# A change to a kernel

A Trainium2 kernel in Tile for eight cores. Each change is traced through the code before it is run; then its result is given, and at the end why.

## The inputs

From the reference program:

~~~python
D_MODEL = 1024
BATCH = 1
SEQ = 256
DEPTH = 1
N_ATTN_HEADS = 8
HEAD_DIM = 64
ATTN_WIDTH = N_ATTN_HEADS * HEAD_DIM
ROT_DIM = HEAD_DIM // 4
ROPE_THETA = 500000.0
MOBA_BLOCK = 256
MOBA_TOP_K = 3
Q_CHUNK = 64
SSM_WIDTH = D_MODEL // 2
SSM_GROUP = 16
N_SSM_GROUPS = SSM_WIDTH // SSM_GROUP
SSM_STATE = 64
DT_MIN = 1e-3
DT_MAX = 1e-1
D_FF = 2816
CONV_WIDTH = 3
IN_WIDTH = 3 * ATTN_WIDTH + SSM_WIDTH + 2 * D_MODEL
LN_EPS = 1e-5
DEEPNORM_ALPHA = (2.0 * DEPTH) ** 0.25
DEEPNORM_BETA = (8.0 * DEPTH) ** -0.25
NEG_INF = -1e30
kernel_name = 'moba_s5_gated_hybrid_deepnorm_block'
~~~

The reference program's inputs, by name, type and shape, before any split over the cores:

~~~text
x: bfloat16 [1, 256, 1024]
w_in: bfloat16 [1, 1024, 4096]
w_attn_proj: bfloat16 [1, 512, 1024]
ssm_a_re: bfloat16 [1, 32, 64]
ssm_a_im: bfloat16 [1, 32, 64]
ssm_log_dt: bfloat16 [1, 32]
ssm_b_re: bfloat16 [1, 32, 64, 16]
ssm_b_im: bfloat16 [1, 32, 64, 16]
ssm_c_re: bfloat16 [1, 32, 16, 64]
ssm_c_im: bfloat16 [1, 32, 16, 64]
ssm_d: bfloat16 [1, 32, 16]
w_glu: bfloat16 [1, 512, 512]
w_ssm_proj: bfloat16 [1, 512, 1024]
w_out: bfloat16 [1, 1024, 1024]
ln1_g: bfloat16 [1, 1024]
ln1_b: bfloat16 [1, 1024]
w_up: bfloat16 [1, 1024, 5632]
conv_w: bfloat16 [1, 3, 5632]
conv_b: bfloat16 [1, 5632]
w_down: bfloat16 [1, 2816, 1024]
ln2_g: bfloat16 [1, 1024]
ln2_b: bfloat16 [1, 1024]
~~~

## The kernel

This version passes the check below.

~~~python
import contextlib
import math
import ml_dtypes
import numpy as np
from concourse import bass, mybir
AX = ("core_a", "core_b", "hbm")
BF = mybir.dt.bfloat16
F32 = mybir.dt.float32
I32 = mybir.dt.int32
ACT = mybir.ActivationFunctionType
ALU = mybir.AluOpType
XAX = mybir.AxisListType.X
GROUPS = [list(range(8))]
ALPHA = 2.0 ** 0.25
EPS = 1e-5
L = 4
NCH = 256 // L
NKV = L + 1 + NCH
PIECES = [(0, 8), (8, 8), (16, 6)]
TWO_PI = 2.0 * math.pi
PI_SAFE = 3.1415925
C_COS, C_SIN = 0, 64
NCF = 128
def input_shard_spec():
    return {
        "w_attn_proj": (None, None, AX),
        "w_ssm_proj": (None, None, AX),
        "w_out": (None, None, AX),
        "w_down": (None, None, AX),
        "ssm_a_re": (None, AX, None),
        "ssm_a_im": (None, AX, None),
        "ssm_log_dt": (None, AX),
        "ssm_b_re": (None, AX, None, None),
        "ssm_b_im": (None, AX, None, None),
        "ssm_c_re": (None, AX, None, None),
        "ssm_c_im": (None, AX, None, None),
        "ssm_d": (None, AX, None),
    }
def _const_tables():
    cf = np.zeros((128, NCF), np.float32)
    inv = 500000.0 ** (-np.arange(0, 16, 2, dtype=np.float32) / np.float32(16))
    ang = np.arange(256, dtype=np.float32)[:, None] * inv[None, :].astype(np.float32)
    cs = np.concatenate([np.cos(ang), np.cos(ang)], axis=1)
    sn = np.concatenate([np.sin(ang), np.sin(ang)], axis=1)
    cf[:, C_COS:C_COS + 64] = cs.reshape(2, 128, 1, 16).repeat(2, 2).transpose(1, 0, 2, 3).reshape(128, 64)
    cf[:, C_SIN:C_SIN + 64] = sn.reshape(2, 128, 1, 16).repeat(2, 2).transpose(1, 0, 2, 3).reshape(128, 64)
    cb = np.zeros((128, 512), np.float32)
    cb[:, 0:128] = np.eye(128)
    cb[:, 128:256] = np.where(np.arange(128)[None, :] > np.arange(128)[:, None], -1e30, 0.0)
    hi = np.float32(ml_dtypes.bfloat16(ALPHA))
    cb[:, 256:384] = np.eye(128) * hi
    cb[:, 384:512] = np.eye(128) * np.float32(ml_dtypes.bfloat16(ALPHA - hi))
    return cf, cb.astype(ml_dtypes.bfloat16)
def kernel(tc, ins, outs):
    nc = tc.nc
    V, S, G, T, SP = nc.vector, nc.scalar, nc.gpsimd, nc.tensor, nc.sync
    cf_np, cb_np = _const_tables()
    cf_d = nc.inline_tensor(cf_np, name="const_f32")
    cb_d = nc.inline_tensor(cb_np, name="const_bf16")
    ENG = mybir.EngineType
    with (
        tc.manual_schedule(engines={ENG.PE, ENG.DVE, ENG.Activation, ENG.Pool, ENG.SP}),
        tc.sbuf_pool(name="sb", bufs=1) as P,
        tc.psum_pool(name="pt", bufs=2) as PT,
        tc.psum_pool(name="pm", bufs=6) as PM,
        contextlib.ExitStack() as comm,
    ):
        def sb(name, shape, dt=BF):
            return P.tile(shape, dt, name=name, tag=name)
        def ptr(name, shape):
            return PT.tile(shape, BF, name=name, tag="pt")
        def pmm(name, shape=(128, 512)):
            return PM.tile(list(shape), F32, name=name, tag="pm")
        P4 = "R (p j) f -> S (R p) j f"
        PT2 = "R p f -> S p R f"
        yg = sb("yg", [128, 2, 4, 128])
        ag = sb("ag", [128, 4, 256])
        wsg = sb("wsg", [128, 8, 8], F32)
        mg = sb("mg", [128, 2, 8, 128])
        rr = sb("rr", [128, 2, 8, 128])
        sg = sb("sg", [128, 8, 2], F32)
        acts = [sb("ac%d" % t, [128, J, 256]) for t, (j0, J) in enumerate(PIECES[:2])]
        ac2 = [sb("ac2%d" % a, [128, PIECES[2][1], 128]) for a in range(2)]
        sg2 = sb("sg2", [128, 8, 4], F32)
        rr2 = sb("rr2", [128, 2, 8, 128])
        gathered = [yg, ag, wsg, mg, rr, sg, *acts, *ac2, sg2, rr2]
        def exchange(parts, behind=(), between=None):
            sent = [send(*p) for p in parts]
            for tile_ in behind:
                G.memset(tile_, 0.0)
            for n, x in enumerate(sent):
                take(x)
                if n == 0 and between is not None:
                    between()
        ones = sb("ones", [128, 512])
        V.memset(ones[:], 1.0)
        epst = sb("epst", [128, 1], F32)
        V.memset(epst[:], EPS)
        stp = sb("stp", [128, 3, NCH], F32)
        for i, v in enumerate((1.0, 4.0, 1.0)):
            V.memset(stp[:, i, :], float(L) if i == 1 else v)
        kv = sb("kv", [128, NKV], F32)
        V.tensor_tensor_scan(kv[:, 0:L + 1], stp[:, 0, 0:L + 1], stp[:, 2, 0:L + 1], -1.0, ALU.mult, ALU.add)
        V.tensor_tensor_scan(kv[:, L + 1:], stp[:, 0, :], stp[:, 1, :], -float(L), ALU.mult, ALU.add)
        warm = sb("warm", [1, 8], F32)
        xs = sb("xs", [128, 2, 1024])
        ldt = sb("ldt", [128, 2])
        are = sb("are", [128, 2])
        aim = sb("aim", [128, 2])
        bre = sb("bre", [128, 2, 2, 16])
        cri = sb("cri", [64, 2, 64])
        dsk = sb("dsk", [64, 1])
        cb = sb("cb", [128, 512])
        cf = sb("cf", [128, NCF], F32)
        SP.dma_start(out=xs[:, 0, :], in_=ins["x"][0][0:128, :])
        SP.dma_start(out=are[:], in_=ins["ssm_a_re"][0].flatten().rearrange("(t q) -> q t", q=128))
        SP.dma_start(out=xs[:, 1, :], in_=ins["x"][0][128:256, :])
        ldv = ins["ssm_log_dt"][0].rearrange("(t g) -> g t", g=2)
        S.dma_start(out=ldt[0:64, :], in_=ldv[0].partition_broadcast(64))
        S.dma_start(out=cb[:, 0:128], in_=cb_d[:, 0:128])
        S.activation(warm[:, 0:1], ones[0:1, 0:1], ACT.Exp)
        for c, nm in enumerate(("ssm_b_re", "ssm_b_im")):
            S.dma_start(out=bre[:, c], in_=ins[nm][0].rearrange("(t g) p h -> (g p) t h", g=2))
        G.dma_start(out=aim[:], in_=ins["ssm_a_im"][0].flatten().rearrange("(t q) -> q t", q=128))
        G.dma_start(out=ldt[64:128, :], in_=ldv[1].partition_broadcast(64))
        cc = comm.enter_context(tc.collective(replica_groups=GROUPS, shared_outs=[t_[:] for t_ in gathered], sems=16))
        slots = iter(cc.sems)
        def send(out, in_, pat):
            slot = next(slots)
            sizes = {"sizes": {"p": 16}} if pat is P4 else {}
            inc = cc.remote_dma_broadcast_einops(out, in_, remote_sem=slot, repeat=pat, **sizes)
            return slot, inc, out
        def take(sent):
            slot, inc, out = sent
            cc.wait_inc(slot, inc, acquire=[out])
        for c, nm in enumerate(("ssm_c_re", "ssm_c_im")):
            G.dma_start(out=cri[:, c], in_=ins[nm][0].rearrange("g h p -> (g h) p"))
        G.dma_start(out=cf[:], in_=cf_d[:, :])
        G.dma_start(out=dsk[:], in_=ins["ssm_d"][0].rearrange("g h -> (g h)").unsqueeze(1))
        G.dma_start(out=cb[:, 128:512], in_=cb_d[:, 128:512])
        kT = sb("kT", [64, L + 1, 64])
        V.memset(kT[:, 0, :], 0.0)
        wbd = sb("wbd", [128, 2, 2, L, 64])
        cpbd = sb("cpbd", [128, 2, 2, L + 1, 64])
        for w in (wbd, cpbd):
            V.memset(w[:].rearrange("p a b c d -> p (a b c d)").bitcast(F32), 0.0)
        cri2 = sb("cri2", [64, 2, 2, 64])
        G.tensor_copy(cri2[:], cri[:].unsqueeze(2).to_broadcast([64, 2, 2, 64]))
        lnb = sb("lnb", [128, 8])
        lbp = sb("lbp", [128, 8, 32])
        G.memset(lbp[:], 0.0)
        cw = sb("cw", [128, 3, 8], F32)
        V.memset(cw[:], 0.0)
        gbs = sb("gbs", [128, 2, 384])
        G.memset(gbs[:, :, 352:384], 0.0)
        gb_bc = sb("gb_bc", [128, 2, 1024])
        ub = sb("ub", [128, 3, 2, 258])
        pid = SP.partition_id()
        w_in = ins["w_in"][0]
        wqkv = sb("wqkv", [128, 8, 3, 64])
        wu = sb("wu", [128, 8, 64])
        def load_win(dst, col, n):
            SP.dma_start(out=dst, in_=w_in[:, bass.ds(pid * n + col, n)].rearrange("(q j) n -> q j n", j=8))
        load_win(wqkv[:, :, 0, :], 0, 64)
        load_win(wqkv[:, :, 1, :], 512, 64)
        load_win(wu[:], 1536, 64)
        load_win(wqkv[:, :, 2, :], 1024, 64)
        wg = sb("wg", [128, 8, 2, 128])
        for i in range(2):
            load_win(wg[:, :, i, :], 2048 + 1024 * i, 128)
        lnc = sb("lnc", [128, 1])
        cwr = sb("cwr", [8, 352])
        rows = sb("rows", [128, 2, 128])
        SP.dma_start(out=lnc[:], in_=ins["ln1_g"][0][bass.ds(pid * 128, 128)].unsqueeze(1))
        SP.dma_start(out=lnb[:], in_=ins["ln1_b"][0].rearrange("(q j) -> q j", j=8))
        for i in range(2):
            SP.dma_start(out=cwr[3 * i:3 * i + 3, :], in_=ins["conv_w"][0][:, bass.ds(pid * 352 + 2816 * i, 352)])
            SP.dma_start(out=cwr[6 + i:7 + i, :], in_=ins["conv_b"][:, bass.ds(pid * 352 + 2816 * i, 352)])
        wa = sb("wa", [128, 4, 128])
        SP.dma_start(out=wa[:], in_=ins["w_attn_proj"][0].rearrange("(q j) n -> q j n", j=4))
        wglu = sb("wglu", [128, 4, 512])
        SP.dma_start(out=wglu[:], in_=ins["w_glu"][0].rearrange("(q j) n -> q j n", j=4))
        ws = sb("ws", [128, 4, 128])
        SP.dma_start(out=ws[:], in_=ins["w_ssm_proj"][0].rearrange("(q j) n -> q j n", j=4))
        xo = sb("xo", [128, 2, 128])
        SP.dma_start(out=xo[:], in_=ins["x"][0][:, bass.ds(pid * 128, 128)].rearrange("(a p) n -> p a n", p=128))
        wout = sb("wout", [128, 8, 128])
        SP.dma_start(out=wout[:], in_=ins["w_out"][0].rearrange("(q j) n -> q j n", j=8))
        wup = sb("wup", [128, 8, 2, 352])
        def load_up(i, h):
            rows_ = slice(2 * h, 2 * h + 2)
            G.memset(wup[0:1, 2 * h:2 * h + 1, i, 0:1], 0.0)
            SP.dma_start(
                out=wup[:, rows_, i, :],
                in_=ins["w_up"][0][:, bass.ds(pid * 352 + 2816 * i, 352)].rearrange("(q j) n -> q j n", j=8)[:, rows_, :],
            )
        wdn = [sb("wdn%d" % t, [128, J, 128]) for t, (j0, J) in enumerate(PIECES)]
        wdv = ins["w_down"][0].rearrange("(r f) n -> r f n", r=8)
        ident = cb[:, 0:128]
        mask = cb[:, 128:256]
        cosv = cf[:, C_COS:C_COS + 64].rearrange("p (a i r) -> p a i r", a=2, i=2)
        sinv = cf[:, C_SIN:C_SIN + 64].rearrange("p (a i r) -> p a i r", a=2, i=2)
        pf = pmm("pf")
        def keep_clock(n):
            for _ in range(n):
                T.matmul(pf[:], lhsT=ones[:, 0:128], rhs=ones[:], start=True, stop=True)
        keep_clock(9)
        dt_t = sb("dt_t", [128, 2], F32)
        S.activation(dt_t[:], ldt[:], ACT.Exp)
        den = sb("den", [128, 4, 2], F32)
        th = sb("th", [128, 2], F32)
        ar = sb("ar", [128, 2], F32)
        V.tensor_mul(ar[:], are[:], dt_t[:])
        V.tensor_mul(th[:], aim[:], dt_t[:])
        magk = sb("magk", [128, 2, L + 1], F32)
        V.tensor_mul(magk[:], kv[:, 0:L + 1].unsqueeze(1).to_broadcast([128, 2, L + 1]), ar[:].unsqueeze(2).to_broadcast([128, 2, L + 1]))
        angt = sb("angt", [128, 2, NKV], F32)
        V.tensor_mul(angt[:], kv.unsqueeze(1).to_broadcast([128, 2, NKV]), th[:].unsqueeze(2).to_broadcast([128, 2, NKV]))
        mag = sb("mag", [128, 2, L + 1], F32)
        S.activation(mag[:], magk[:], ACT.Exp)
        S.activation(warm[:, 1:2], mag[0:1, 0, 0:1], ACT.Sin)
        d0 = sb("d0", [128, 2, 2, NCH], F32)
        for c in range(2):
            G.tensor_copy(d0[:, c], mag[:, :, L:L + 1].to_broadcast([128, 2, NCH]))
        G.memset(d0[:, :, :, 0:1], 0.0)
        qi = sb("qi", [128, 2, NKV], I32)
        V.tensor_scalar(qi[:], angt[:], 1.0 / TWO_PI, None, ALU.mult)
        V.tensor_mul(den[:, 0], are[:], are[:])
        V.tensor_mul(den[:, 1], aim[:], aim[:])
        sarg = sb("sarg", [128, 2, 2, NKV], F32)
        rr0 = sb("rr0", [128, 2, NKV], F32)
        V.scalar_tensor_tensor(rr0[:], qi[:], -TWO_PI, angt[:], ALU.mult, ALU.add)
        V.tensor_add(den[:, 2], den[:, 0], den[:, 1])
        V.tensor_scalar(sarg[:, 0], rr0[:], PI_SAFE, -PI_SAFE, ALU.min, ALU.max)
        V.reciprocal(den[:, 3], den[:, 2])
        inv = sb("inv", [128, 2, 2], F32)
        xT = sb("xT", [128, 2, 8, 128])
        xsv = xs[:].rearrange("p a (q j) -> p a j q", j=8)
        def x_transpose(a):
            ptx = ptr("pxt", [128, 8, 128])
            for j in range(8):
                T.transpose(ptx[:, j, :], xsv[:, a, j, :], ident)
            return ptx
        ptx0 = x_transpose(0)
        rr1 = sb("rr1", [128, 2, NKV], F32)
        V.scalar_tensor_tensor(rr1[:], sarg[:, 0], -1.0, sarg[:, 0], ALU.mult, ALU.max)
        V.tensor_mul(inv[:, 0], are[:], den[:, 3])
        V.tensor_scalar(sarg[:, 1], rr1[:], -1.0, math.pi / 2, ALU.mult, ALU.add)
        V.scalar_tensor_tensor(inv[:, 1], aim[:], -1.0, den[:, 3], ALU.mult, ALU.mult)
        V.tensor_copy(xT[:, 0], ptx0[:])
        ptx1 = x_transpose(1)
        sc = sb("sc", [128, 2, 2, NKV], F32)
        S.activation(sc[:], sarg[:], ACT.Sin)
        S.copy(xT[:, 1], ptx1[:])
        pct = ptr("pct", [128, 2, 64])
        for c in range(2):
            T.transpose(pct[:, c, :], cri2[:, c], cb[0:64, 0:64])
        keep_clock(3)
        cTc = sb("cTc", [128, 2, 2, 16])
        for t in range(2):
            for g2 in range(2):
                g = 2 * t + g2
                S.copy(cTc[64 * g2:64 * g2 + 64, :, t, :], pct[64 * g2:64 * g2 + 64, :, 16 * g:16 * g + 16])
        pw = sb("pw", [128, 2, 2, L + 1], F32)
        V.tensor_mul(pw[:, 0], mag[:], sc[:, 1, :, 0:L + 1])
        V.tensor_mul(pw[:, 1], mag[:], sc[:, 0, :, 0:L + 1])
        pwd = sb("pwd", [128, 2, 2, L], F32)
        V.tensor_sub(pwd[:], pw[:, :, :, 1:L + 1], pw[:, :, :, 0:L])
        pzz = sb("pzz", [128, 2, 2, 2, L], F32)
        for c in range(2):
            V.tensor_mul(pzz[:, c], pwd[:], inv[:, c].unsqueeze(1).unsqueeze(3).to_broadcast([128, 2, 2, L]))
        pz = sb("pz_", [128, 2, 2, L], F32)
        V.tensor_sub(pz[:, 0], pzz[:, 0, 0], pzz[:, 1, 1])
        V.tensor_add(pz[:, 1], pzz[:, 0, 1], pzz[:, 1, 0])
        w4 = sb("w4", [128, 4, 2, L, 16], F32)
        wk = sb("wk", [128, 2, 2, L, 16])
        sh = [128, 2, L, 16]
        def pb(c):
            return pz[:, c].unsqueeze(3).to_broadcast(sh)
        def bbc(c):
            return bre[:, c].unsqueeze(2).to_broadcast(sh)
        pq = pmm("pq", (128, 2, 2, 64))
        def qk_proj(a):
            for j in range(8):
                T.matmul(pq[:, a], lhsT=xT[:, a, j, :], rhs=wqkv[:, j, 0:2, :], start=j == 0, stop=j == 7)
        for a in range(2):
            qk_proj(a)
        qk = sb("qk", [128, 2, 2, 64])
        rot = sb("rot", [128, 2, 2, 2, 16], F32)
        pu = pmm("pu", (64, 256))
        for j in range(8):
            T.matmul(pu[:], lhsT=wu[:, j, :], rhs=xT[:, :, j, :], start=j == 0, stop=j == 7)
        uT = sb("uT", [128, 256])
        S.copy(qk[:, :, :, 16:64], pq[:, :, :, 16:64])
        G.tensor_mul(w4[:, 2], pb(0), bbc(1))
        V.tensor_mul(w4[:, 0], pb(0), bbc(0))
        V.tensor_mul(w4[:, 1], pb(1), bbc(1))
        V.tensor_mul(w4[:, 3], pb(1), bbc(0))
        V.tensor_sub(wk[:, :, 0], w4[:, 0], w4[:, 1])
        V.scalar_tensor_tensor(wk[:, :, 1], w4[:, 2], -1.0, w4[:, 3], ALU.mult, ALU.subtract)
        for t in range(2):
            for g2 in range(2):
                g = 2 * t + g2
                o_, i_ = wbd[64 * g2:64 * g2 + 64, t, :, :, 16 * g:16 * g + 16], wk[64 * g2:64 * g2 + 64, t]
                if t == 0:
                    V.tensor_copy(o_, i_)
                else:
                    S.copy(o_, i_)
        S.copy(uT[0:64, :], pu[:])
        S.copy(uT[64:128, 1:256], pu[:, 0:255])
        V.tensor_mul(rot[:, 0], pq[:, :, :, 0:16], cosv)
        V.tensor_mul(rot[:, 1], pq[:, :, :, 0:16], sinv)
        V.tensor_sub(qk[:, :, :, 0:8], rot[:, 0, :, :, 0:8], rot[:, 1, :, :, 8:16])
        V.tensor_add(qk[:, :, :, 8:16], rot[:, 1, :, :, 0:8], rot[:, 0, :, :, 8:16])
        pwt = [ptr("pwt", [128, 2, 2, 128]), PM.tile([128, 2, 2, 128], BF, name="pwt1", tag="pm")]
        wT = sb("wT", [128, 2, 2, 2, 128])
        for t in range(2):
            for c in range(2):
                for m in range(L // 2):
                    T.transpose(pwt[t][:, c, m, :], wbd[:, t, c, 2 * m:2 * m + 2, :], ident)
        V.tensor_copy(wT[:, 0], pwt[0][:])
        V.tensor_copy(wT[:, 1], pwt[1][:])
        pqt = ptr("pqt", [64, 2, 256])
        for i in range(2):
            for a in range(2):
                T.transpose(pqt[:, i, a * 128:(a + 1) * 128], qk[:, a, i, :], ident)
        qkT = sb("qkT", [64, 2, 256])
        S.copy(qkT[:], pqt[:])
        S.activation(warm[:, 2:3], sc[0:1, 0, 0, 0:1], ACT.Exp)
        dgd = sb("dgd", [64, 64])
        G.tensor_mul(dgd[:], cb[0:64, 0:64], dsk[:, 0:1].to_broadcast([64, 64]))
        cp4 = sb("cp4", [128, 4, 2, L + 1, 16], F32)
        cpc = sb("cpc", [128, 2, 2, L + 1, 16])
        shc = [128, 2, L + 1, 16]
        for n, (c, d) in enumerate(((0, 0), (1, 1), (0, 1), (1, 0))):
            G.tensor_mul(cp4[:, n], cTc[:, c].unsqueeze(2).to_broadcast(shc), pw[:, d].unsqueeze(3).to_broadcast(shc))
        G.tensor_sub(cpc[:, 0], cp4[:, 0], cp4[:, 1])
        G.tensor_add(cpc[:, 1], cp4[:, 2], cp4[:, 3])
        for t in range(2):
            for g2 in range(2):
                g = 2 * t + g2
                G.tensor_copy(cpbd[64 * g2:64 * g2 + 64, :, t, :, 16 * g:16 * g + 16], cpc[64 * g2:64 * g2 + 64, :, t])
        dgc = sb("dgc", [128, 3, 6, 128])
        def conv_diag(E, t, k):
            M = 16 * PIECES[t][1]
            E.tensor_scalar(dgc[0:M, t, k, 0:M], cb[0:M, 0:M], cw[0:M, t, k:k + 1], None, ALU.mult)
        pe = pmm("pe", (128, 2, 2, NCH))
        uTv = uT[:].rearrange("p (j s) -> p s j", s=L)
        for c in range(2):
            for t in range(2):
                for m in range(L // 2):
                    T.matmul(pe[:, c, t, :], lhsT=wT[:, t, c, m, :], rhs=uTv[:, L - 1 - 2 * m, :], start=m == 0, stop=m == L // 2 - 1)
        pS = [pmm("pS", (128, 256)) for a in range(2)]
        T.matmul(pS[0][:, 0:128], lhsT=ident, rhs=mask, start=True, stop=False)
        T.matmul(pS[0][:, 0:128], lhsT=qkT[:, 0, 0:128], rhs=qkT[:, 1, 0:128], start=False, stop=True)
        T.matmul(pS[1][:], lhsT=qkT[:, 0, 128:256], rhs=qkT[:, 1, :], start=True, stop=False)
        T.matmul(pS[1][:, 128:256], lhsT=ident, rhs=mask, start=False, stop=True)
        cos4 = sc[:, 1, :, L + 1:].unsqueeze(1).to_broadcast([128, 2, 2, NCH])
        sin4 = sc[:, 0, :, L + 1:].unsqueeze(1).to_broadcast([128, 2, 2, NCH])
        mm1 = sb("mm1", [128, 2, 2, NCH], F32)
        mm2 = sb("mm2", [128, 2, 2, NCH], F32)
        V.tensor_mul(mm1[:], pe[:], cos4)
        V.tensor_mul(mm2[:], pe[:], sin4)
        mx = sb("mx", [128, 2], F32)
        nmx = sb("nmx", [128, 2], F32)
        V.reduce_max(mx[:, 0:1], pS[0][:, 0:128], XAX)
        V.reduce_max(mx[:, 1:2], pS[1][:], XAX)
        ff = sb("ff", [128, 2, 2, NCH], F32)
        V.tensor_sub(ff[:, 0], mm1[:, 0], mm2[:, 1])
        V.tensor_scalar(nmx[:], mx[:], -0.125, None, ALU.mult)
        V.tensor_add(ff[:, 1], mm1[:, 1], mm2[:, 0])
        gg = sb("gg", [128, 2, 2, NCH], F32)
        V.tensor_tensor_scan(
            gg[:].rearrange("p a b c -> p (a b c)"), d0[:].rearrange("p a b c -> p (a b c)"),
            ff[:].rearrange("p a b c -> p (a b c)"), 0.0, ALU.mult, ALU.add,
        )
        pv = pmm("pv", (128, 2, 64))
        for a in range(2):
            for j in range(8):
                T.matmul(pv[:, a], lhsT=xT[:, a, j, :], rhs=wqkv[:, j, 2, :], start=j == 0, stop=j == 7)
        pcw = ptr("pcw", [128, 3, 8])
        for t, (j0, J) in enumerate(PIECES):
            M = 16 * J
            T.transpose(pcw[0:M, t, :], cwr[:, 16 * j0:16 * (j0 + J)], cb[0:8, 0:8])
        vt = sb("vt", [128, 2, 64])
        S.copy(vt[:], pv[:])
        S.copy(cw[:, 0:2, :], pcw[:, 0:2, :])
        S.copy(cw[0:96, 2, :], pcw[0:96, 2, :])
        for t, k in ((0, 3), (0, 4), (0, 5), (1, 3), (1, 4)):
            conv_diag(G, t, k)
        pg = [pmm("pg", (128, 256)) for i in range(2)]
        def gate_proj(i, j0=0, j1=8):
            for j in range(j0, j1):
                T.matmul(pg[i][:], lhsT=wg[:, j, i, :], rhs=xT[:, :, j, :], start=j == 0, stop=j == 7)
        pk = pmm("pk", (64, L, 64))
        for k in range(L):
            if k == 0:
                T.matmul(pk[:, 0, :], lhsT=dgd[:], rhs=cb[0:64, 0:64], start=True, stop=False)
            n = 0
            for t in range(2):
                for c in range(2):
                    T.matmul(pk[:, k, :], lhsT=wbd[:, t, c, k, :], rhs=cpbd[:, c, t, 0, :], start=n == 0 and k > 0, stop=n == 3)
                    n += 1
        gate_proj(0, 0, 8)
        pr = sb("pr", [128, 2, 256])
        sm = sb("sm", [128, 2], F32)
        S.activation(pr[:, 0, 0:128], pS[0][:, 0:128], ACT.Exp, bias=nmx[:, 0:1], scale=0.125, accum_out=sm[:, 0:1])
        S.activation(pr[:, 1, :], pS[1][:], ACT.Exp, bias=nmx[:, 1:2], scale=0.125, accum_out=sm[:, 1:2])
        S.copy(kT[:, 1:L + 1, :], pk[:])
        S.activation(warm[:, 3:4], sm[0:1, 1:2], ACT.Gelu_apprx_tanh)
        gate_proj(1, 0, 4)
        py = pmm("py", (128, L // 2, NCH))
        uTp = uTv[0:64].rearrange("p (m s) j -> p s m j", s=2)
        for s in range(2):
            T.matmul(py[:], lhsT=kT[:, 1 - s:3 - s, :], rhs=uTp[:, s], start=s == 0, stop=False)
        for s in range(2):
            T.matmul(py[:, 1, :], lhsT=kT[:, 3 - s:5 - s, :], rhs=uTp[:, s, 0, :], start=False, stop=False)
        mm3 = sb("mm3", [128, 2, 2, NCH], F32)
        mm4 = sb("mm4", [128, 2, 2, NCH], F32)
        V.tensor_mul(mm3[:], gg[:], cos4)
        V.tensor_mul(mm4[:], gg[:], sin4)
        hh = sb("hh", [128, 2, 2, NCH])
        V.tensor_add(hh[:, 0], mm3[:, 0], mm4[:, 1])
        V.tensor_sub(hh[:, 1], mm3[:, 1], mm4[:, 0])
        rs = sb("rs", [128, 2], F32)
        V.reciprocal(rs[:], sm[:])
        pn = sb("pn", [128, 2, 256])
        V.tensor_scalar(pn[:, 0, 0:128], pr[:, 0, 0:128], rs[:, 0:1], None, ALU.mult)
        V.tensor_scalar(pn[:, 1, :], pr[:, 1, :], rs[:, 1:2], None, ALU.mult)
        for m in range(L // 2):
            n = 0
            for c in range(2):
                for t in range(2):
                    n += 1
                    T.matmul(py[:, m, 1:NCH], lhsT=cpbd[:, c, t, 2 * m + 1:2 * m + 3, :], rhs=hh[:, c, t, 0:NCH - 1], start=False, stop=n == 4 and m == L // 2 - 1)
        yT = sb("yT", [64, 2, 128])
        yTv = yT[:].rearrange("p a (j m g) -> p a g m j", g=2, m=L // 2)
        for a in range(2):
            for g in range(2):
                S.activation(yTv[:, a, g], py[64 * g:64 * g + 64, :, 32 * a:32 * a + 32], ACT.Gelu_apprx_tanh)
        ppt = ptr("ppt", [128, 3, 128])
        T.transpose(ppt[:, 0, :], pn[:, 0, 0:128], ident)
        T.transpose(ppt[:, 1, :], pn[:, 1, 0:128], ident)
        T.transpose(ppt[:, 2, :], pn[:, 1, 128:256], ident)
        pnT = sb("pnT", [128, 3, 128])
        S.copy(pnT[:], ppt[:])
        pxm = PT.tile([128, 2], F32, name="pxm", tag="pt")
        for a in range(2):
            for j in range(8):
                T.matmul(pxm[:, a:a + 1], lhsT=xT[:, a, j, :], rhs=ones[:, 0:1], start=j == 0, stop=j == 7)
        lncf = sb("lncf", [128, 1], F32)
        V.tensor_copy(lncf[:], lnc[:])
        identf = sb("identf", [128, 128], F32)
        V.tensor_copy(identf[:], ident)
        cws = sb("cws", [128, 2, 3, 2], F32)
        V.reduce_sum(cws[:, 0], cw[:, :, 0:6].rearrange("p t (i k) -> p t i k", i=2), XAX)
        for t, k in ((1, 5), (2, 3), (2, 4), (2, 5)):
            conv_diag(V, t, k)
        xnm = sb("xnm", [128, 2], F32)
        xoc = sb("xoc", [128, 2, 128])
        V.tensor_scalar(xnm[:], pxm[:], -1.0 / 1024, None, ALU.mult)
        V.tensor_copy(lbp[:, :, 0:1], lnb[:].unsqueeze(2))
        for a in range(2):
            V.tensor_scalar(xoc[:, a], xo[:, a], xnm[:, a:a + 1], None, ALU.add)
        wsl = sb("wsl", [128, 8], F32)
        V.reduce_sum(wsl[:], wout[:], XAX)
        gate_proj(1, 4, 6)
        keep_clock(1)
        pa = pmm("pa", (64, 256))
        T.matmul(pa[:, 0:128], lhsT=vt[:, 0, :], rhs=pnT[:, 0, :], start=True, stop=True)
        T.matmul(pa[:, 128:256], lhsT=vt[:, 0, :], rhs=pnT[:, 1, :], start=True, stop=False)
        T.matmul(pa[:, 128:256], lhsT=vt[:, 1, :], rhs=pnT[:, 2, :], start=False, stop=True)
        aT = sb("aT", [64, 256])
        S.copy(aT[:], pa[:])
        sent = [send(yg[:, a], yT[:, a, :], P4) for a in range(2)]
        load_up(0, 0)
        load_up(0, 1)
        sent += [send(ag[:], aT[:], P4), send(wsg[:], wsl[:], PT2)]
        for i, h in ((0, 2), (0, 3), (1, 0), (1, 1)):
            load_up(i, h)
        for x in sent:
            take(x)
        gate_proj(1, 6, 8)
        tg = sb("tg", [128, 2, 256], F32)
        ga = sb("ga", [128, 2, 256], F32)
        S.activation(tg[:, 0], pg[0][:], ACT.Tanh, scale=0.5)
        tz = sb("tz", [128, 2, 4, 128])
        s2 = sb("s2", [128, 2, 4, 128])
        wgluv = wglu[:].rearrange("q j (m i) -> q j i m", i=4)
        pSs = pmm("pSs", (128, 2, 128))
        pA = pmm("pA", (128, 2, 128))
        m1 = sb("m1", [128, 2, 128], F32)
        m2 = sb("m2", [128, 2, 128], F32)
        mb = sb("mb", [128, 2, 128])
        def glu_mm(a, h):
            p = pmm("pz", (128, 2, 128))
            for i in range(2):
                for j in range(4):
                    T.matmul(p[:, i, :], lhsT=wgluv[:, j, 2 * h + i, :], rhs=yg[:, a, j, :], start=j == 0, stop=j == 3)
            return p
        def glu_act(a, h, p):
            ii = slice(2 * h, 2 * h + 2)
            S.activation(tz[:, a, ii], p[:], ACT.Tanh, scale=0.5)
        def glu_mul(a, h):
            ii = slice(2 * h, 2 * h + 2)
            if a == 0:
                V.scalar_tensor_tensor(s2[:, a, ii], tz[:, a, ii], 1.0, yg[:, a, ii, :], ALU.add, ALU.mult)
            else:
                V.tensor_mul(s2[:, a, ii], tz[:, a, ii], yg[:, a, ii, :])
        def s_proj(a, js, src=None, start=False, stop=False):
            for j in js:
                m = s2[:, a, j, :] if src is None else src[:, a, j, :]
                T.matmul(pSs[:, a, :], lhsT=ws[:, j, :], rhs=m, start=start and j == js[0], stop=stop and j == js[-1])
        def a_proj(a):
            for j in range(4):
                T.matmul(pA[:, a, :], lhsT=wa[:, j, :], rhs=ag[:, j, a * 128:(a + 1) * 128], start=j == 0, stop=j == 3)
        def merge_mul(a):
            V.tensor_mul(m2[:, a], pSs[:, a, :], ga[:, 1, a * 128:(a + 1) * 128])
        def merge_add(a):
            V.tensor_add(mb[:, a, :], m2[:, a], m1[:, a])
        def attn_gate(a):
            V.tensor_mul(m1[:, a], pA[:, a, :], ga[:, 0, a * 128:(a + 1) * 128])
        for t, k in ((0, 0), (0, 1), (0, 2), (2, 0), (2, 1)):
            conv_diag(G, t, k)
        V.tensor_scalar(ga[:, 0], tg[:, 0], 0.5, 0.5, ALU.mult, ALU.add)
        z00 = glu_mm(0, 0)
        glu_act(0, 0, z00)
        S.activation(tg[:, 1], pg[1][:], ACT.Tanh, scale=0.5)
        glu_mul(0, 0)
        V.tensor_scalar(ga[:, 1], tg[:, 1], 0.25, 0.25, ALU.mult, ALU.add)
        z01 = glu_mm(0, 1)
        glu_act(0, 1, z01)
        glu_mul(0, 1)
        z10 = glu_mm(1, 0)
        glu_act(1, 0, z10)
        s_proj(0, (0, 1), start=True)
        z11 = glu_mm(1, 1)
        glu_act(1, 1, z11)
        a_proj(0)
        nws = sb("nws", [128, 8], F32)
        nwm = sb("nwm", [128, 8], F32)
        V.reduce_sum(nws[:], wsg[:].rearrange("p r j -> p j r"), XAX)
        glu_mul(1, 0)
        V.tensor_scalar(nwm[:], nws[:], -1.0 / 1024, None, ALU.mult)
        attn_gate(0)
        s_proj(0, (2, 3), stop=True)
        merge_mul(0)
        glu_mul(1, 1)
        merge_add(0)
        wouc = sb("wouc", [128, 8, 128])
        def centre_v(js):
            for j in js:
                V.tensor_scalar(wouc[:, j], wout[:, j], nwm[:, j:j + 1], None, ALU.add)
        for j in range(4):
            S.activation(wouc[:, j], wout[:, j], ACT.Identity, bias=nwm[:, j:j + 1])
        a_proj(1)
        attn_gate(1)
        s_proj(1, (0, 1, 2, 3), src=yg, start=True)
        s_proj(1, (0, 1, 2, 3), stop=True)
        centre_v((4,))
        merge_mul(1)
        merge_add(1)
        centre_v((5, 6, 7))
        conv_diag(V, 2, 2)
        sent = []
        for a in range(2):
            sent.append(send(mg[:, a], mb[:, a, :], P4))
        load_up(1, 2)
        load_up(1, 3)
        for x in sent:
            take(x)
        px = [pmm("px", (128, 128)) for a in range(2)]
        for a in range(2):
            for i in range(2):
                T.matmul(px[a][:], lhsT=xoc[:, a, :], rhs=cb[:, 256 + 128 * i:384 + 128 * i], start=i == 0, stop=False)
        pgbs = [pmm("pgb", (128, 352)), None]
        def bias_up(i, js=range(8)):
            if pgbs[i] is None:
                pgbs[i] = pmm("pgb", (128, 352))
            pgb = pgbs[i]
            for j in js:
                r = 32 * (j % 4)
                T.matmul(pgb[r:r + 32, :], lhsT=lbp[:, j, :], rhs=wup[:, j, i, :], start=j < 4, stop=j >= 4, tile_position=(0, r))
            if js[-1] == 7:
                (V.tensor_copy if i else S.copy)(gbs[:, i, 0:352], pgb[:])
        bias_up(0)
        S.activation(warm[:, 4:5], epst[0:1, 0:1], ACT.Sqrt)
        rg = sb("rg", [128, 2, 128])
        sq = sb("sq", [128, 2, 128])
        rf = sb("rf", [128, 2, 128], F32)
        for a in range(2):
            for j in range(8):
                T.matmul(px[a][:], lhsT=wouc[:, j, :], rhs=mg[:, a, j, :], start=False, stop=j == 7)
            V.tensor_scalar(rg[:, a, :], px[a][:], lncf[:, 0:1], None, ALU.mult)
            S.activation(sq[:, a, :], px[a][:], ACT.Square, scale=1.0 / 32)
        for a in range(2):
            S.activation(rf[:, a, :], px[a][:], ACT.Copy, scale=lncf[:, 0:1])
        bias_up(1, range(0, 6))
        keep_clock(1)
        p1 = pmm("p1", (128, 2))
        for a in range(2):
            T.matmul(p1[:, a:a + 1], lhsT=sq[:, a, :], rhs=ones[:, 0:1], start=True, stop=True)
        st = sb("st", [128, 2], F32)
        V.tensor_copy(st[:], p1[:])
        sent = [send(rr[:, 0], rg[:, 0, :], P4)]
        sent += [send(rr[:, 1], rg[:, 1, :], P4), send(sg[:], st[:], PT2)]
        for w in [rows[0:1, 0:1, 0:1], gb_bc[0:1, :, 0:1]] + [w[0:1, 0:1, 0:1] for w in wdn]:
            G.memset(w, 0.0)
        for x in sent:
            take(x)
        for i, nm in enumerate(("ln1_b", "ln2_g")):
            SP.dma_start(out=rows[:, i, :], in_=ins[nm][0][bass.ds(pid * 128, 128)].partition_broadcast(128))
        for t, (j0, J) in enumerate(PIECES):
            SP.dma_start(out=wdn[t][:], in_=wdv[:, 16 * j0:16 * (j0 + J), :].rearrange("r (p j) n -> r p (j n)", j=J))
        for i, nm in enumerate(("ln2_g", "ln2_b")):
            SP.dma_start(out=gb_bc[:, i, :], in_=ins[nm][0].partition_broadcast(128))
        def token_stats(tag, sg_t):
            red = sb("red" + tag, [128, 2, 2], F32)
            cst = sb("cst" + tag, [128, 6, 2], F32)
            V.reduce_sum(red[:], sg_t[:].rearrange("p r (s a) -> p s a r", s=2), XAX)
            V.scalar_tensor_tensor(cst[:, 1], red[:, 0], -1.0 / 1048576, red[:, 0], ALU.mult, ALU.mult)
            V.tensor_scalar(cst[:, 5], red[:, 0], -1.0 / 1024, None, ALU.mult)
            V.scalar_tensor_tensor(cst[:, 2], cst[:, 1], EPS, red[:, 1], ALU.add, ALU.add)
            V.tensor_scalar(cst[:, 2], cst[:, 2], EPS, None, ALU.max)
            S.activation(cst[:, 4], cst[:, 2], ACT.Sqrt)
            return red, cst
        order = [(t, i) for t in range(3) for i in (0, 1)]
        pups = {}
        def up_main(n, a, js=range(8)):
            t, i = order[n]
            j0, J = PIECES[t]
            M = 16 * J
            if n not in pups:
                pups[n] = pmm("pup", (128, 2, 128))
            p = pups[n]
            for j in js:
                o, r = (p[0:M], rr[:, :, j, :]) if a is None else (p[0:M, a, :], rr[:, a, j, :])
                T.matmul(o, lhsT=wup[:, j, i, 16 * j0:16 * (j0 + J)], rhs=r, start=j == 0, stop=j == 7)
        def up_evac(n, a=None):
            t, i = order[n]
            M = 16 * PIECES[t][1]
            if a is None:
                V.tensor_mul(ub[0:M, t, i, 2:258], pups[n][0:M], rstd[0:M, :])
            else:
                ta = slice(128 * a, 128 * a + 128)
                V.tensor_mul(ub[0:M, t, i, 2 + 128 * a:130 + 128 * a], pups[n][0:M, a, :], rstd[0:M, ta])
        gls = {}
        def conv_gate(t, h=slice(0, 256)):
            M = 16 * PIECES[t][1]
            if t not in gls:
                gls[t] = sb("gl%d" % t, [128, 256])
            n = h.stop - h.start
            pc = pmm("pc", (128, n))
            for k in range(3):
                T.matmul(pc[0:M], lhsT=dgc[0:M, t, 3 + k, 0:M], rhs=ub[0:M, t, 1, k + h.start:k + h.stop], start=k == 0, stop=k == 2)
            S.activation(gls[t][0:M, h], pc[0:M], ACT.Gelu_apprx_tanh, bias=cwb[0:M, t, 1:2])
        ats = {}
        cvs = {}
        def conv_tap(t):
            M = 16 * PIECES[t][1]
            cv = cvs[t] = sb("cv%d" % t, [128, 2, 256])
            S.activation(cv[0:M, 0], ub[0:M, t, 0, 2:258], ACT.Identity, bias=cwb[0:M, t, 0:1], scale=cw[0:M, t, 2:3])
        def conv_val(t, part=None):
            M = 16 * PIECES[t][1]
            cv = cvs[t]
            if part != 1:
                ats[t] = sb("at%d" % t, [128, 256])
                V.scalar_tensor_tensor(cv[0:M, 1], ub[0:M, t, 0, 1:257], cw[0:M, t, 1:2], cv[0:M, 0], ALU.mult, ALU.add)
            if part != 0:
                V.scalar_tensor_tensor(cv[0:M, 0], ub[0:M, t, 0, 0:256], cw[0:M, t, 0:1], cv[0:M, 1], ALU.mult, ALU.add)
        pvs = {}
        def conv_val_pe(t, halves=(slice(0, 256),)):
            M = 16 * PIECES[t][1]
            if t not in pvs:
                ats[t] = sb("at%d" % t, [128, 256])
                pvs[t] = pmm("pcv", (128, 256))
            for h in halves:
                for k in range(3):
                    T.matmul(pvs[t][0:M, h], lhsT=dgc[0:M, t, k, 0:M], rhs=ub[0:M, t, 0, k + h.start:k + h.stop], start=k == 0, stop=k == 2)
        def conv_out(t, ta=slice(0, 256)):
            M = 16 * PIECES[t][1]
            if t in pvs:
                V.scalar_tensor_tensor(ats[t][0:M, ta], pvs[t][0:M, ta], cwb[0:M, t, 0:1], gls[t][0:M, ta], ALU.add, ALU.mult)
                return
            V.tensor_mul(ats[t][0:M, ta], cvs[t][0:M, 0, ta], gls[t][0:M, ta])
        red1 = sb("red1", [128, 2], F32)
        rstc = sb("rstc", [128, 2, 2], F32)
        V.reduce_sum(red1[:], sg[:].rearrange("p r a -> p a r"), XAX)
        S.activation(rstc[:, 0], red1[:], ACT.Sqrt, bias=epst[:, 0:1])
        V.reciprocal(rstc[:, 1], rstc[:, 0])
        S.activation(warm[:, 5:6], rstc[0:1, 0, 0:1], ACT.Gelu_apprx_tanh)
        up_main(0, 0)
        up_main(1, 0)
        bias_up(1, range(6, 8))
        up_main(0, 1)
        up_main(1, 1, range(0, 5))
        pbc = pmm("pbc", (128, 256))
        for a in range(2):
            T.transpose(pbc[:, a * 128:(a + 1) * 128], rstc[:, 1, a:a + 1].to_broadcast([128, 128]), identf[:])
        rstd = sb("rstd", [128, 256], F32)
        V.tensor_copy(rstd[:], pbc[:])
        up_main(1, 1, range(5, 8))
        pbw = PT.tile([128, 3, 2], F32, name="pbw", tag="pt")
        for t in range(3):
            for i in range(2):
                T.matmul(pbw[:, t, i:i + 1], lhsT=gbs[:, i, 128 * t:128 * t + 128], rhs=ones[:, 0:1], start=True, stop=True)
        cwb = sb("cwb", [128, 3, 2], F32)
        V.tensor_scalar(ub[:, :, :, 0:2], pbw[:].unsqueeze(3).to_broadcast([128, 3, 2, 2]), -1.0, None, ALU.mult)
        V.tensor_mul(cws[:, 1], cws[:, 0], pbw[:])
        up_evac(0)
        V.tensor_add(cwb[:], cws[:, 1], cw[:, :, 6:8])
        up_evac(1)
        conv_tap(0)
        up_main(2, None)
        up_evac(2)
        conv_val(0)
        up_main(3, None, range(0, 4))
        conv_gate(0)
        conv_tap(1)
        conv_out(0)
        up_main(3, None, range(4, 8))
        up_evac(3)
        up_main(4, None)
        conv_gate(1)
        conv_val(1, 0)
        up_evac(4)
        conv_val(1, 1)
        conv_out(1)
        for a in range(2):
            up_main(5, a)
            if a == 0:
                conv_val_pe(2)
        for a in range(2):
            up_evac(5, a)
        def act(t, j, a):
            return ac2[a][:, j, :] if t == 2 else acts[t][:, j, a * 128:(a + 1) * 128]
        pd = [pmm("pd", (128, 128)) for a in range(2)]
        def down(t, a, js=None):
            j0, J = PIECES[t]
            for j in js or range(J):
                T.matmul(pd[a][:], lhsT=act(t, j, a), rhs=wdn[t][:, j, :], start=j0 + j == 0, stop=j0 + j == 21)
        sent = [send(acts[t][:], ats[t][:], P4) for t in range(2)]
        take(sent[0])
        down(0, 0, range(0, 6))
        conv_gate(2, slice(0, 128))
        conv_gate(2, slice(128, 256))
        down(0, 0, range(6, 8))
        down(0, 1)
        for a in range(2):
            conv_out(2, slice(128 * a, 128 * a + 128))
        prt = PT.tile([128, 2, 128], F32, name="prt", tag="pt")
        for a in range(2):
            T.transpose(prt[:, a, :], rf[:, a, :], identf[:])
        sent += [send(ac2[a][:], ats[2][0:96, 128 * a:128 * a + 128], P4) for a in range(2)]
        for x in sent[1:]:
            take(x)
        ht = sb("ht", [128, 2, 128], F32)
        for a in range(2):
            V.scalar_tensor_tensor(ht[:, a, :], prt[:, a, :], rstc[:, 1, a:a + 1], rows[:, 0, :], ALU.mult, ALU.add)
        S.activation(warm[:, 6:7], epst[0:1, 0:1], ACT.Sqrt)
        for t in (1, 2):
            for a in range(2):
                down(t, a)
        r2 = sb("r2", [128, 2, 128], F32)
        sq2 = sb("sq2", [128, 2, 128])
        st2 = sb("st2", [128, 4], F32)
        r2g = sb("r2g", [128, 2, 128])
        for a in range(2):
            V.scalar_tensor_tensor(r2[:, a, :], ht[:, a, :], ALPHA, pd[a][:], ALU.mult, ALU.add, accum_out=st2[:, a:a + 1])
        S.activation(sq2[:, 0, :], r2[:, 0, :], ACT.Square, scale=1.0 / 32, accum_out=st2[:, 2:3])
        V.scalar_tensor_tensor(sq2[:, 1, :], r2[:, 1, :], 1.0 / 1024, r2[:, 1, :], ALU.mult, ALU.mult, accum_out=st2[:, 3:4])
        for a in range(2):
            V.tensor_mul(r2g[:, a, :], r2[:, a, :], rows[:, 1, :])
        po = [[pmm("po") for n in range(2)] for a in range(2)]
        dgs = sb("dgs", [128, 3, 2, 128])
        def po_add(a, n, lhsT, rhs, start, stop):
            T.matmul(po[a][n][:], lhsT=lhsT, rhs=rhs, start=start, stop=stop)
        def diag(E, i, a, col):
            E.tensor_scalar(dgs[:, i, a, :], ident, col, None, ALU.mult)
        late = {}
        def stats2():
            red2, cst2 = late["cst"] = token_stats("b", sg2)
            V.reciprocal(cst2[:, 3], cst2[:, 4])
            V.tensor_mul(cst2[:, 0], cst2[:, 5], cst2[:, 3])
            diag(G, 2, 0, cst2[:, 0, 0:1])
        for a in range(2):
            po_add(a, 1, ident, gb_bc[:, 1, 512:1024], True, False)
        keep_clock(4)
        exchange([(sg2[:], st2[:], PT2)] + [(rr2[:, a], r2g[:, a, :], PT2) for a in range(2)], between=stats2)
        red2, cst2 = late["cst"]
        diag(V, 0, 0, cst2[:, 5, 0:1])
        diag(V, 1, 0, cst2[:, 4, 0:1])
        diag(V, 0, 1, cst2[:, 5, 1:2])
        diag(V, 1, 1, cst2[:, 4, 1:2])
        diag(V, 2, 1, cst2[:, 0, 1:2])
        ob = sb("ob", [128, 2, 1024])
        for a in range(2):
            po_add(a, 0, ident, rr2[:, a, 0:4, :], True, False)
            po_add(a, 0, dgs[:, 0, a, :], gb_bc[:, 0, 0:512], False, False)
            po_add(a, 0, dgs[:, 1, a, :], gb_bc[:, 1, 0:512], False, True)
            S.activation(ob[:, a, 0:512], po[a][0][:], ACT.Copy, scale=cst2[:, 3, a:a + 1])
            po_add(a, 1, dgs[:, 2, a, :], gb_bc[:, 0, 512:1024], False, True)
            V.scalar_tensor_tensor(
                ob[:, a, 512:1024].rearrange("p (r f) -> p r f", r=4), rr2[:, a, 4:8, :], cst2[:, 3, a:a + 1],
                po[a][1][:].rearrange("p (r f) -> p r f", r=4), ALU.mult, ALU.add,
            )
            for n in range(2):
                cols = slice(n * 512, (n + 1) * 512)
                (S if a == 1 and n == 0 else SP).dma_start(out=outs[0][0][a * 128:(a + 1) * 128, cols], in_=ob[:, a, cols])
~~~

## The check

Each version is built for the chip and then run in the instruction-level simulator with its race detector on. The run must end, and the outputs must be finite and agree with the reference within bounds. A version can fail by a data race, a semaphore race, a deadlock, NaN or inf, wrong values, a read of memory that it has not written, or a refusal by the build. The simulator fills memory that was never written with NaN and refuses most reads of bytes that still belong to an earlier tile. Tile gives a tile its slot at its first write; tiles of one tag take their slots in the order in which the code first writes them, while other ready work may be reordered; a deadlock over slots is found when the kernel is built.

## Change 1, to the kernel above

~~~diff
--- before.py
+++ after.py
@@ -187,13 +187,15 @@
         wout = sb("wout", [128, 8, 128])
         SP.dma_start(out=wout[:], in_=ins["w_out"][0].rearrange("(q j) n -> q j n", j=8))
         wup = sb("wup", [128, 8, 2, 352])
-        def load_up(i, h):
+        def load_up(i, h, gate=True):
             rows_ = slice(2 * h, 2 * h + 2)
-            G.memset(wup[0:1, 2 * h:2 * h + 1, i, 0:1], 0.0)
+            if gate:
+                G.memset(wup[0:1, 2 * h:2 * h + 1, i, 0:1], 0.0)
             SP.dma_start(
                 out=wup[:, rows_, i, :],
                 in_=ins["w_up"][0][:, bass.ds(pid * 352 + 2816 * i, 352)].rearrange("(q j) n -> q j n", j=8)[:, rows_, :],
             )
+        load_up(0, 0, gate=False)
         wdn = [sb("wdn%d" % t, [128, J, 128]) for t, (j0, J) in enumerate(PIECES)]
         wdv = ins["w_down"][0].rearrange("(r f) n -> r f n", r=8)
         ident = cb[:, 0:128]
@@ -444,6 +446,7 @@
         T.transpose(ppt[:, 2, :], pn[:, 1, 128:256], ident)
         pnT = sb("pnT", [128, 3, 128])
         S.copy(pnT[:], ppt[:])
+        gate_proj(1, 4, 8)
         pxm = PT.tile([128, 2], F32, name="pxm", tag="pt")
         for a in range(2):
             for j in range(8):
@@ -464,8 +467,6 @@
             V.tensor_scalar(xoc[:, a], xo[:, a], xnm[:, a:a + 1], None, ALU.add)
         wsl = sb("wsl", [128, 8], F32)
         V.reduce_sum(wsl[:], wout[:], XAX)
-        gate_proj(1, 4, 6)
-        keep_clock(1)
         pa = pmm("pa", (64, 256))
         T.matmul(pa[:, 0:128], lhsT=vt[:, 0, :], rhs=pnT[:, 0, :], start=True, stop=True)
         T.matmul(pa[:, 128:256], lhsT=vt[:, 0, :], rhs=pnT[:, 1, :], start=True, stop=False)
@@ -473,14 +474,12 @@
         aT = sb("aT", [64, 256])
         S.copy(aT[:], pa[:])
         sent = [send(yg[:, a], yT[:, a, :], P4) for a in range(2)]
-        load_up(0, 0)
         load_up(0, 1)
         sent += [send(ag[:], aT[:], P4), send(wsg[:], wsl[:], PT2)]
-        for i, h in ((0, 2), (0, 3), (1, 0), (1, 1)):
+        for i, h in ((0, 2), (0, 3), (1, 0), (1, 1), (1, 2)):
             load_up(i, h)
         for x in sent:
             take(x)
-        gate_proj(1, 6, 8)
         tg = sb("tg", [128, 2, 256], F32)
         ga = sb("ga", [128, 2, 256], F32)
         S.activation(tg[:, 0], pg[0][:], ACT.Tanh, scale=0.5)
@@ -525,11 +524,11 @@
         V.tensor_scalar(ga[:, 0], tg[:, 0], 0.5, 0.5, ALU.mult, ALU.add)
         z00 = glu_mm(0, 0)
         glu_act(0, 0, z00)
+        glu_mul(0, 0)
         S.activation(tg[:, 1], pg[1][:], ACT.Tanh, scale=0.5)
-        glu_mul(0, 0)
-        V.tensor_scalar(ga[:, 1], tg[:, 1], 0.25, 0.25, ALU.mult, ALU.add)
         z01 = glu_mm(0, 1)
         glu_act(0, 1, z01)
+        V.tensor_scalar(ga[:, 1], tg[:, 1], 0.25, 0.25, ALU.mult, ALU.add)
         glu_mul(0, 1)
         z10 = glu_mm(1, 0)
         glu_act(1, 0, z10)
@@ -537,16 +536,16 @@
         z11 = glu_mm(1, 1)
         glu_act(1, 1, z11)
         a_proj(0)
+        s_proj(0, (2, 3), stop=True)
+        attn_gate(0)
+        merge_mul(0)
+        merge_add(0)
+        glu_mul(1, 0)
         nws = sb("nws", [128, 8], F32)
         nwm = sb("nwm", [128, 8], F32)
         V.reduce_sum(nws[:], wsg[:].rearrange("p r j -> p j r"), XAX)
-        glu_mul(1, 0)
         V.tensor_scalar(nwm[:], nws[:], -1.0 / 1024, None, ALU.mult)
-        attn_gate(0)
-        s_proj(0, (2, 3), stop=True)
-        merge_mul(0)
         glu_mul(1, 1)
-        merge_add(0)
         wouc = sb("wouc", [128, 8, 128])
         def centre_v(js):
             for j in js:
@@ -565,7 +564,6 @@
         sent = []
         for a in range(2):
             sent.append(send(mg[:, a], mb[:, a, :], P4))
-        load_up(1, 2)
         load_up(1, 3)
         for x in sent:
             take(x)
~~~

### Trace

1. The diff, in its own order.
   - `load_up` gets `gate=True`, and the memset becomes conditional. `load_up(0, 0, gate=False)` is added after `wout`'s load, and the later `load_up(0, 0)` goes.
   - `gate_proj(1, 4, 8)` is added after `S.copy(pnT[:], ppt[:])`. The pieces `(1, 4, 6)` and `(1, 6, 8)` and one `keep_clock(1)` go. This touches `pg[1]` and `pf`, both of tag "pm".
   - `load_up(1, 2)` moves from the `mg` exchange into the loop of the first exchange.
   - In the GLU section, `glu_mul(0, 0)` and the `ga[:, 1]` line shift.
   - `s_proj(0, (2, 3), stop=True)`, `attn_gate(0)`, `merge_mul(0)` and `merge_add(0)` move ahead of `glu_mul(1, 0)` and the `nws` reduction.

2. Ungated load. Does any byte of `wup` lose its writer, or get a second one?
   - The early call has `rows_ = slice(0, 2)`, i=0, so the SP DMA writes `wup[:, 0:2, 0, :]`.
   - The remaining calls are (0,1), (0,2), (0,3), (1,0), (1,1), (1,2) and (1,3). For i=0 the rows are 0:2, 2:4, 4:6, 6:8, and i=1 gets the same four. All 16 (row, i) pairs are filled once.
   - A later memset hits `wup[0:1, 2h:2h+1, i, 0:1]`: row 2 for (0,1), row 4 for (0,2). None lands in rows 0:2 of i=0.
   - `wup` has a tag of its own in a pool with bufs=1, so no earlier tile holds those bytes.
   - `pid` and `ins` exist by then, and the shape [128, 2, 352] matches the source slice.

3. Was the dropped memset needed for correctness? For (0,0) it wrote element `wup[0, 0, 0, 0]` to zero, and the DMA then overwrote that element. Its visible effect was to hold the SP DMA back until Pool reached that place. Without it the only data the DMA reads is its DRAM source, a kernel input. The first reader is `bias_up(0)`, `rhs=wup[:, j, i, :]`, far later; the dependence is on a tile write and Tile supplies the wait.

4. `load_up(1, 2)` earlier. It memsets `wup[0:1, 4:5, 1, 0:1]` on Pool, then the SP DMA fills rows 4:6 of i=1. On Pool its neighbours are now the memset of (1,1) before it and, after the takes, `conv_diag(G, 0, 0)`. The DMA on SP waits on the memset, which takes no data from another core. In the `mg` exchange `load_up(1, 3)` remains between the sends and the takes. Nothing there read rows 4:6 of i=1, so no wait was lost.

5. Send slots. The `send` calls number 4 (yg twice, ag, wsg), 2 for mg, 3 for rr and sg, 4 for acts and ac2, and 3 at the end: 16, matching `sems=16`. The diff neither adds nor reorders a send.

6. `gate_proj(1, 4, 8)`. The group in `pg[1]` opens with j=0 in `gate_proj(1, 0, 4)`, now continues with j=4..7, and closes at j=7. Could another start clear its bits in between? Between them come `py` matmuls with `start=s == 0` and the `ppt` transposes. The Trainium skill states that a first matmul clears the whole 2 KiB bank on the quadrants it writes. `pg[1]`, `py` and `ppt` are separate live tiles, each padded to a bank, so neither reaches it. The previous version held this group open longer, past `pxm` and `pa`. The operands `wg` and `xT` were already consumed by the j=0..3 part. All eight terms enter once: 0–3, then 4–7.

7. Slots of "pm", six of them, with `pf` live to the end because later `keep_clock` calls remain. First writes near here run pv, pk, pg0, pg1, py, pa, then z00, z01, z10, pSs, z11, pA.
   - At `pa`: pf, pg0, pg1, py and at most older tiles whose readers (the two Exps on pS, the copies of pv and pk) precede it on Scalar.
   - `gate_proj(1, 4, 8)` takes no new slot, as `pg[1]` was written already.
   - z00 needs a free slot: pf, pg0, pg1, py, pa hold five at most. py is freed by the Gelu reads and pa by `S.copy(aT[:], pa[:])`.
   - For z01 onward, releases come from `tg[:, 0]`, `glu_act(0, 0)` and `tg[:, 1]`, all earlier in Scalar's order. No cycle.

8. GLU reorder, per engine.
   - Scalar: old order tanh pg0, act z00, tanh pg1, act z01; new order the same.
   - Vector: `ga[:, 0]`, `glu_mul(0, 0)`, `ga[:, 1]`, `glu_mul(0, 1)`; also the same.
   - Only the program text moves, and `tg[:, 1]` is still written before `ga[:, 1]` reads it.

9. The merge of half 0.
   - TensorE order was `a_proj(0)`, `s_proj(0, (2, 3))`, `a_proj(1)`, and stays so. The second reads `s2[:, 0, 2:4]` from `glu_mul(0, 1)`, which is earlier in the text.
   - Vector is now `attn_gate(0)` (reads pA half 0, writes m1), `merge_mul(0)` (reads the closed pSs half 0 and `ga[:, 1]`, writes m2), `merge_add(0)`, `glu_mul(1, 0)`, `nws`, `nwm`, `glu_mul(1, 1)`. Each operand has its writer above it.

10. Does Vector waiting on TensorE close a cycle? `merge_mul(0)` waits for `s_proj(0, (2, 3))`, which follows z11 and `a_proj(0)` on TensorE. z11 needs only `yg`, `wglu` and a slot that z00 or an older tile frees through Scalar. None of these waits on `glu_mul(1, 0)`, now behind. Scalar's `wouc` lines wait on `nwm`, which Vector reaches later; Scalar holds no work ahead that Vector needs, since `glu_act(1, 1)` precedes them. No cycle.

11. Bank conflicts in pSs and pA. `a_proj(1)` writes pA's bank after `attn_gate(0)` read it, and `s_proj(1, ..., start=True)` writes pSs's bank after `merge_mul(0)`. In program order the Vector reads come first, so Tile's same-bank tracking inserts the waits. That start clears bits over half 0 of pSs, but its group has already stopped, so no partial sum is lost.

12. Removed `keep_clock(1)`: it wrote only `pf`, which no instruction reads. No data or wait depended on it.

13. Weighing. No fault came out of the steps. The riskiest new access is the early ungated write of `wup[:, 0:2, 0, :]`, closed by `wup` having its own tag and by later memsets indexing `2 * h` with h at least 1 for i=0. Next comes the earlier `merge_mul(0)`, closed by `s_proj(0, (2, 3), stop=True)` standing above it. The forecast is that the version should pass.

Verdict before the run: it passes the check (chance of passing: 93 in 100).

### Result

The version passed the check.

## Why change 1 passed

A near version read memory that it had not written, or went out of bounds:

~~~text
concourse.bass_interp.WorkerFailure: Worker process crashed during simulation: 2 (exit code 1), 3 (exit code 1), 4 (exit code 1), 6 (exit code 1), 7 (exit code 1)
Worker 2 raised RuntimeError: Attempt to read data for sbuf tensor wup_203 (id: 53) accessed memory that's uninitialized
(The other workers' errors are in this exception's `raised`, and on stderr.)
~~~

From that version to this one:

~~~diff
--- before.py
+++ after.py
@@ -188,11 +188,13 @@
         SP.dma_start(out=wout[:], in_=ins["w_out"][0].rearrange("(q j) n -> q j n", j=8))
         wup = sb("wup", [128, 8, 2, 352])
-        def load_up(i, h):
+        def load_up(i, h, gate=True):
             rows_ = slice(2 * h, 2 * h + 2)
-            G.memset(wup[0:1, 2 * h:2 * h + 1, i, 0:1], 0.0)
+            if gate:
+                G.memset(wup[0:1, 2 * h:2 * h + 1, i, 0:1], 0.0)
             SP.dma_start(
                 out=wup[:, rows_, i, :],
                 in_=ins["w_up"][0][:, bass.ds(pid * 352 + 2816 * i, 352)].rearrange("(q j) n -> q j n", j=8)[:, rows_, :],
             )
+        load_up(0, 0, gate=False)
         wdn = [sb("wdn%d" % t, [128, J, 128]) for t, (j0, J) in enumerate(PIECES)]
         wdv = ins["w_down"][0].rearrange("(r f) n -> r f n", r=8)
~~~

`wup` is read in whole rows. `bias_up(0)` takes `rhs=wup[:, j, i, :]` for j = 0 to 7, and `up_main` later slices the same rows, so every (row, i) pair needs a load. The change deletes the late `load_up(0, 0)`, the only writer of `wup[:, 0:2, 0, :]`. The line that keeps the kernel right is the new `load_up(0, 0, gate=False)` after `wup = sb("wup", ...)`. With it, eight calls of two rows fill all 16 pairs once.

The near version differs by that call and the `gate` switch alone: it lacks both. There the seven remaining loads cover 14 pairs, rows 0 and 1 of i=0 get nothing, and the run ended with `sbuf tensor wup_203` accessing memory that is uninitialized. The message names the tensor, not the reader; the first is likely the j=0 matmul of `bias_up(0)`.

Dropping the memset in the early call is harmless: it zeroed one element that the same call's DMA overwrote, and it mattered only for delaying that DMA. `wup` has its own tag at bufs=1, so the early DMA lands on no other tile's bytes. The deciding rule, that most reads of memory that was never written are refused, comes from the message and the check.

On a chip. No chip run of this version is shown, and a pass in the simulator leaves that open.

The trace in hindsight. Step 2 decided it: it lists the rows each call fills and finds "All 16 (row, i) pairs are filled once", which is 8 calls of 2 rows, and the near run shows what happens with 7. The pass settles for the simulator the doubts over the ungated write (steps 2 and 3), the "pm" slots (step 7), and the earlier `merge_mul(0)` (steps 9 to 11). The 16 sends of step 5 recount as 4, 2, 3, 4 and 3. No step rests on left-out lines.

To carry over. When a change moves one call of a loader that fills a tile piece by piece, list the pieces all remaining calls fill and compare them with what the first full read covers.
